# A change to a kernel

A Trainium2 kernel in Tile. Each change is traced through the code before it is run; then its result is given, and at the end why.

## The inputs

From the reference program:

~~~python
D_MODEL = 1024
BATCH = 1
SEQ = 1024
DEPTH = 1
D_RNN = D_MODEL
RNN_HEADS = 8
RNN_BLOCK = D_RNN // RNN_HEADS
RNN_CONV = 4
RG_C = 8.0
ATT_HEADS = 8
HEAD_DIM = 128
ATT_WIDTH = ATT_HEADS * HEAD_DIM
Q_BLOCK = 128
D_FF = 3 * D_MODEL
FFN_CONV = 3
EPS = 1e-6
IN_SPLITS = (D_RNN, D_RNN, ATT_WIDTH, ATT_WIDTH, ATT_WIDTH, D_MODEL, D_MODEL)
D_IN = sum(IN_SPLITS)
kernel_name = "hybrid_rglru_stickbreak_adaln_convffn"
_drawn_inputs = setup_inputs
def setup_inputs(seed: int = 0) -> dict:
    key = jax.random.key(seed)
    ks = jax.random.split(key, 24)
    n = jax.random.normal
    L, D = DEPTH, D_MODEL
    u = jax.random.uniform(ks[10], (L, D_RNN), minval=0.9, maxval=0.999)
    a0 = u ** (1.0 / RG_C)
    lam = jnp.log(a0) - jnp.log1p(-a0)
    return {
        "x": n(ks[0], (BATCH, SEQ, D), jnp.float32),
        "c": n(ks[1], (BATCH, D), jnp.float32),
        "ada_w": n(ks[2], (L, D, 6 * D), jnp.float32) * (0.5 * D ** -0.5),
        "ada_b": n(ks[3], (L, 6 * D), jnp.float32) * 0.01,
        "norm1_g": 1.0 + 0.05 * n(ks[4], (L, D), jnp.float32),
        "w_in": n(ks[5], (L, D, D_IN), jnp.float32) * D ** -0.5,
        "conv_w": n(ks[6], (L, RNN_CONV, D_RNN), jnp.float32) * RNN_CONV ** -0.5,
        "conv_b": n(ks[7], (L, D_RNN), jnp.float32) * 0.01,
        "rg_wa": n(ks[8], (L, RNN_HEADS, RNN_BLOCK, RNN_BLOCK), jnp.float32) * RNN_BLOCK ** -0.5,
        "rg_ba": n(ks[9], (L, D_RNN), jnp.float32) * 0.01,
        "rg_wx": n(ks[11], (L, RNN_HEADS, RNN_BLOCK, RNN_BLOCK), jnp.float32) * RNN_BLOCK ** -0.5,
        "rg_bx": n(ks[12], (L, D_RNN), jnp.float32) * 0.01,
        "rg_lambda": lam.astype(jnp.float32),
        "q_norm_g": 1.0 + 0.05 * n(ks[13], (L, HEAD_DIM), jnp.float32),
        "k_norm_g": 1.0 + 0.05 * n(ks[14], (L, HEAD_DIM), jnp.float32),
        "w_out": n(ks[15], (L, D, D), jnp.float32) * D ** -0.5,
        "norm2_g": 1.0 + 0.05 * n(ks[16], (L, D), jnp.float32),
        "ffn_up": n(ks[17], (L, D, 2 * D_FF), jnp.float32) * D ** -0.5,
        "ffn_conv_w": n(ks[18], (L, FFN_CONV, 2 * D_FF), jnp.float32) * FFN_CONV ** -0.5,
        "ffn_conv_b": n(ks[19], (L, 2 * D_FF), jnp.float32) * 0.01,
        "ffn_down": n(ks[20], (L, D_FF, D), jnp.float32) * D_FF ** -0.5,
    }
def setup_inputs(seed=0):
    import zlib
    import numpy as np
    out = dict(_drawn_inputs(seed))
    spreads = {}
    factors = {'ada_b': 2.856,
     'conv_b': 5.451,
     'rg_ba': 64.0,
     'rg_bx': 25.317,
     'q_norm_g': 8.0,
     'k_norm_g': 8.0,
     'ffn_conv_b': 8.0}
    for name, (base, spread) in spreads.items():
        noise = np.random.default_rng([zlib.crc32(name.encode()), seed]).standard_normal(out[name].shape)
        drawn = base * np.exp(spread * noise) if base else spread * noise
        out[name] = __import__('jax').numpy.asarray(drawn.astype(out[name].dtype))
    for name, factor in factors.items():
        out[name] = (out[name] * factor).astype(out[name].dtype)
    return out
~~~

## The kernel

This version passes the check below. Parts that the changes do not touch are left out, as marked.

~~~python
import math
from contextlib import ExitStack
import concourse.bass as bass
import concourse.tile as tile
from concourse import mybir
from concourse._compat import with_exitstack
from concourse.masks import make_identity
F32 = mybir.dt.float32
F32R = mybir.dt.float32r
I32 = mybir.dt.int32
BF16 = mybir.dt.bfloat16
AF = mybir.ActivationFunctionType
ALU = mybir.AluOpType
P = 128
S = 1024
D = 1024
NB = D // P
H2 = 512
HEADS = 8
DFF = 3072
NF = DFF // P
GRP = 6
EPS = 1e-6
RG_C = 8.0
COLS = [("g1", 8), ("cb", 8), ("ba", 8), ("bx", 8), ("lam", 8), ("g2", 8), ("gq", 1), ("gk", 1), ("cw", 32),
        ("ab", 48), ("fb", 48), ("fw", 144)]
BUFS = {"raw": 2, "wh": 4, "wl": 4, "pre": 4, "beta": 3, "sg": 4}
WHOLE = (5, 7)
AHEAD = 2000
@with_exitstack
def trunk(ctx, tc, x, x_t, c, cols, ada_t, w_in, rg_w, w_out, ffn_up, ffn_down, out):
# ... lines 32 to 38 left out
    cst = ctx.enter_context(tc.tile_pool(name="cst", bufs=1))
    A = ctx.enter_context(tc.tile_pool(name="A", bufs=32))
    B = ctx.enter_context(tc.tile_pool(name="B", bufs=8))
    W = ctx.enter_context(tc.tile_pool(name="W", bufs=2))
    def atile(name):
        return A.tile([P, H2], F32R, tag="a", name=name)
    def btile(name):
        return B.tile([P, S], F32, tag="b", name=name)
    def lo_of(out_, full, hi_):
        return tt(out=out_, in0=full, in1=hi_.bitcast(F32), op=ALU.subtract)
    ident = cst.tile([P, P], F32, name="ident")
    make_identity(nc, ident)
    sel = W.tile([P, 4, P], F32, tag="raw", name="sel").rearrange("p k m -> p (k m)")[:, :256].rearrange("p (a b) -> p a b", a=16)
# ... lines 52 to 54 left out
    selr = cst.tile([P, 16, 16], F32R, name="selr")
    nc.vector.tensor_copy(selr, sel)
    par = cst.tile([P, sum(k for _, k in COLS)], F32, name="par")
    nc.sync.dma_start(par, cols)
    mod = cst.tile([P, 48], F32, name="mod")
# ... lines 60 to 63 left out
    def col(name, j=0, k=1):
        return par[:, first[name] + j:first[name] + j + k]
    one = ExitStack()
    pp = one.enter_context(tc.tile_pool(name="m1p", bufs=1, space=bass.MemoryType.PSUM))
    cb = one.enter_context(tc.tile_pool(name="cb", bufs=1)).tile([P, D], F32, name="cb")
    gqs = cst.tile([P, 1], F32, name="gqs")
    def rsqrt(pool, src, p, n, scale, name):
        m = pool.tile([P, n], F32, tag="rs_m", name=name + "m", bufs=1)[:p]
        y = pool.tile([P, n], I32, tag="rs_y", name=name + "y", bufs=1)[:p]
        r = pool.tile([P, n], F32, tag="rs_r", name=name + "r", bufs=1)[:p]
        t = pool.tile([P, n], F32, tag="rs_t", name=name + "t", bufs=1)[:p]
# ... lines 75 to 78 left out
        for _ in range(3):
# ... lines 80 to 86 left out
    s1 = cst.tile([P, NB], F32, name="s1")
    s2 = cst.tile([P, NB], F32, name="s2")
    sp8 = cst.tile([P, NB], F32, name="sp8")
    nsp8 = cst.tile([P, NB], F32, name="nsp8")
    m1 = one.enter_context(tc.tile_pool(name="m1", bufs=1))
    def wsplit(w, j, n, name, ahead=AHEAD, lo_eng=None):
        kk = 4 // n
        parts = []
        with tc.high_priority(offset=ahead):
            for i in range(NB // kk):
                raw = W.tile([P, kk, n * P], F32, tag="raw", name=f"{name}r{i}", bufs=2)
                for b in range(n):
                    nc.sync.dma_start(raw[:, :, b * P:(b + 1) * P], w[j + b, :, kk * i:kk * i + kk, :])
                wh = W.tile([P, kk, n * P], F32R, tag="wh", name=f"{name}h{i}", bufs=4)
                wl = W.tile([P, kk, n * P], F32R, tag="wl", name=f"{name}l{i}", bufs=4)
                nc.scalar.copy(wh, raw)
                (lo_eng or nc.vector).tensor_tensor(out=wl, in0=raw, in1=wh.bitcast(F32), op=ALU.subtract)
                parts.append((wh, wl))
        return parts
    def dot(t, n):
        stt(out=t, in0=t, scalar=1.0, in1=cb, op0=ALU.mult, op1=ALU.mult, accum_out=mod[:, n:n + 1])
    def modulate(t, n):
        dot(t, n)
        tt(out=mod[:, n:n + 1], in0=mod[:, n:n + 1], in1=col("ab", n), op=ALU.add)
    def halves(t, hf):
        return t[:, hf * H2:(hf + 1) * H2]
    def gemm(acc, parts, hi, lo, hfs, ks=range(NB)):
        for k in ks:
            wh, wl = parts[k // 4]
            for i, (w, r) in enumerate(((wh, hi), (wh, lo), (wl, hi))):
                for hf in hfs:
                    mm(acc[hf], w[:, k % 4], r[k][hf], start=(k == 0 and i == 0), stop=(k == NB - 1 and i == 2))
    ab1 = cst.tile([P, NB], F32, name="ab1")
    nc.vector.tensor_scalar_add(ab1, col("ab", 8, 8), 1.0)
    ada_rows = ada_t.rearrange("(n p) k -> n p k", p=P)
    def load_modulation(j):
        if j == 0:
            both = m1.tile([P, 2, D], F32, tag="vh", name="ada0")
# ... lines 125 to 127 left out
        elif j % 3 < 2:
            both = m1.tile([P, 2, D], F32, tag=("vh", "vl")[j % 3], name=f"ada{j}")
            nc.sync.dma_start(both, ada_t.rearrange("(n p) k -> p n k", p=P)[:, j:j + 9:8, :])
            sh, sc = both[:, 0], both[:, 1]
        else:
            sh = m1.tile([P, D], F32, tag="ah", name=f"ada{j}", bufs=2)
            sc = m1.tile([P, D], F32, tag="al", name=f"ada{8 + j}", bufs=2)
# ... lines 135 to 137 left out
    def scale_shift(j, sc, sh):
        if j:
            dot(sc, 8 + j)
        dot(sh, j)
        stt(out=s1[:, j:j + 1], in0=mod[:, 8 + j:9 + j], scalar=ab1[:, j:j + 1], in1=col("g1", j),
            op0=ALU.add, op1=ALU.mult)
        return tt(out=mod[:, j:j + 1], in0=mod[:, j:j + 1], in1=col("ab", j), op=ALU.add)
    def first_split(comp, rtag, htag, ltag, eng):
        parts = []
        for i in range(2):
            raw = (W if rtag == "raw" else m1).tile([P, 4, P], F32, tag=rtag, name=f"w{comp}_0r{i}", bufs=BUFS[rtag])
            nc.sync.dma_start(raw, w_in[comp * NB, :, 4 * i:4 * i + 4, :])
            wh = (W if htag == "wh" else m1).tile([P, 4, P], F32R, tag=htag, name=f"w{comp}_0h{i}", bufs=BUFS[htag])
            wl = (W if ltag == "wl" else m1).tile([P, 4, P], F32R, tag=ltag, name=f"w{comp}_0l{i}", bufs=BUFS[ltag])
            nc.scalar.copy(wh, raw)
            eng.tensor_tensor(out=wl, in0=raw, in1=wh.bitcast(F32), op=ALU.subtract)
            parts.append((wh, wl))
        return parts
    R2 = 32 + NB
    tmp = m1.tile([P, H2], F32, tag="prr", name="sel2f", bufs=4)[:, :NB * R2].rearrange("p (a b) -> p a b", a=NB)
# ... lines 158 to 161 left out
    sel2 = m1.tile([P, H2], F32R, tag="prr", name="sel2", bufs=4)[:, :NB * R2].rearrange("p (a b) -> p a b", a=NB)
    nc.vector.tensor_copy(sel2, tmp)
    er = m1.tile([P, NB, P], F32R, tag="ada", name="er")[:R2]
# ... lines 165 to 167 left out
    eps = cst.tile([P, 1], F32, name="eps")
# ... lines 169 to 173 left out
    ada0 = load_modulation(0)
    first_w = {3: first_split(3, "raw", "wh", "wl", nc.gpsimd)}
    first_w[2] = first_split(2, "pre", "wh", "wl", nc.gpsimd)
    ada1 = load_modulation(1)
    first_w[6] = first_split(6, "pre", "beta", "sg", nc.gpsimd)
    st = pp.tile([P, H2], F32, tag="st", name="stx")[:R2, :P]
    with tc.high_priority(offset=AHEAD):
        for j in range(NB):
            sq = m1.tile([P, S], F32, tag="y", name=f"sq{j}", bufs=2)
# ... lines 183 to 186 left out
            else:
                sh = m1.tile([P, S], F32R, tag="ah", name=f"sh{j}", bufs=2)
                sl_ = m1.tile([P, S], F32R, tag="al", name=f"sl{j}", bufs=2)
# ... lines 190 to 196 left out
                terms = [(sel2, sh), (sel2, sl_)]
            for n, (sel_, s_) in enumerate(terms):
                for t in range(NB):
                    mm(st, sel_[:, t], s_[:, t * P:(t + 1) * P], start=(j + t + n == 0),
                       stop=(j == NB - 1 and t == NB - 1 and n == len(terms) - 1))
        dot(ada0[0], 8)
        def small(tag, dt=F32):
            return m1.tile([P, P], dt, tag=tag, name=f"x{tag}")[:R2]
# ... lines 205 to 215 left out
        rbs = m1.tile([P, S], F32, tag="y", name="rbs", bufs=2)
        rb = [pp.tile([P, H2], F32, tag=tag, name=f"rb{tag}") for tag in ("st", "py")]
# ... lines 218 to 223 left out
    first_acc = {comp: [pp.tile([P, H2], F32, tag=tag, name=f"acc{comp}_0_{hf}", bufs=2) for hf in range(2)]
# ... lines 225 to 246 left out
    tu = cst.tile([P, NB], F32, name="tu")
    ts_ = cst.tile([P, NB], F32, name="ts_")
    tz = cst.tile([P, NB], F32, name="tz")
# ... lines 250 to 266 left out
    dram = ctx.enter_context(tc.tile_pool(name="dr", bufs=1, space=bass.MemoryType.DRAM))
    ybd = dram.tile([HEADS, P, S], F32, name="ybd")
    gts = dram.tile([2, D], F32, name="gts")
    rkd = dram.tile([HEADS, S], F32, name="rkd")
    x2d = dram.tile([NB, P, D], F32, name="x2d")
    h2d = dram.tile([NB, P, H2], F32, name="h2d")
    yed = dram.tile([NF, P, S], F32, name="yed")
    td = dram.tile([NF, P, S], F32, name="td")
    def proj(comp, h, evac):
        parts = wsplit(w_in, comp * NB + h, 1, f"w{comp}_{h}") if h or comp not in first_acc else None
        for hf in range(2):
            if parts:
                acc = pp.tile([P, H2], F32, tag="acc", name=f"acc{comp}_{h}_{hf}", bufs=2)
                gemm({hf: acc}, parts, hi, lo, (hf,))
            else:
                acc = first_acc[comp][hf]
            with tc.high_priority(offset=AHEAD):
                evac(hf, acc)
    def pre(name):
        return m1.tile([P, H2], F32, tag="pre", name=name, bufs=4)
    def prr(name):
        return m1.tile([P, H2], F32R, tag="prr", name=name, bufs=4)
    def squares(st, base, hf, acc, nm):
        sh, sq, sl_ = prr(f"sh{nm}"), pre(f"sq{nm}"), prr(f"sl{nm}")
        act(sh, acc, AF.Square)
        act(sq, acc, AF.Square)
        lo_of(sl_, sq, sh)
        for s_ in (sh, sl_):
            for t in range(4):
                row = base + 4 * hf + t
                mm(st, selr[:, row], s_[:, t * P:(t + 1) * P], start=(row == 0 and s_ is sh),
                   stop=(row == 15 and s_ is sl_))
    def qk(h):
        st = pp.tile([P, H2], F32, tag="st", name=f"st{h}", bufs=1)[:16, :P]
        kg = [None, None]
        def evac_k(hf, acc):
            kg[hf] = pre(f"kg{h}_{hf}")
            act(kg[hf], acc, AF.Identity, scale=col("gk"))
            squares(st, 0, hf, acc, f"k{h}_{hf}")
        qh = B.tile([P, S], F32R, tag="b", name=f"qh{h}")
        ql = B.tile([P, S], F32R, tag="b", name=f"ql{h}")
        def evac_q(hf, acc):
            act(halves(qh, hf), acc, AF.Identity, scale=gqs)
            stt(out=halves(ql, hf), in0=acc, scalar=gqs, in1=halves(qh, hf).bitcast(F32),
                op0=ALU.mult, op1=ALU.subtract)
            squares(st, 8, hf, acc, f"q{h}_{hf}")
        proj(3, h, evac_k)
        proj(2, h, evac_q)
        with tc.high_priority(offset=AHEAD):
            r16 = rsqrt(m1, st, 16, P, 1.0 / P, f"r{h}")
            ptr = pp.tile([P, H2], F32, tag="st", name=f"rt{h}", bufs=1)[:, :16]
            nc.tensor.transpose(ptr, r16, ident[:16, :16])
            rkq = m1.tile([P, 24], F32, tag="rkq", name=f"rkq{h}", bufs=2)
# ... lines 320 to 322 left out
            kh = B.tile([P, S], F32R, tag="b", name=f"kh{h}")
            kl = B.tile([P, S], F32R, tag="b", name=f"kl{h}")
            for hf in range(2):
                rb = m1.tile([P, H2], F32, tag="prr", name=f"rb{h}_{hf}", bufs=4)
# ... lines 327 to 331 left out
    def values(h):
        parts = wsplit(w_in, 4 * NB + h, 2, f"wv{h}")
        vh = m1.tile([P, NB, 2 * P], F32R, tag="vh", name=f"vh{h}")
        vl = m1.tile([P, NB, 2 * P], F32R, tag="vl", name=f"vl{h}")
        for tq in range(4):
            hf = tq // 2
            acc = pp.tile([P, H2], F32, tag="acc", name=f"accv{h}_{tq}", bufs=2)
            for k in range(NB):
                wh, wl = parts[k // 2]
                for t in range(2):
                    ts_ = slice((tq % 2 * 2 + t) * P, (tq % 2 * 2 + t + 1) * P)
                    for i, (r, w) in enumerate(((hi, wh), (hi, wl), (lo, wh))):
                        mm(acc[:, t * 2 * P:(t + 1) * 2 * P], r[k][hf][:, ts_], w[:, k % 2],
                           start=(k == 0 and i == 0 and t == 0),
# ... lines 346 to 352 left out
    def attention(h, y, qh, ql, kh, kl, rkq, vt):
        vh, vl = vt
        d0 = (h % 2) * P
        for g in range(NB // 2):
            nslab = (2 * g + 5) // 4
            ah = [m1.tile([P, 4, 2, P], F32R, tag="ah", name=f"ah{h}_{g}_{i}", bufs=2) for i in range(nslab)]
            al = [m1.tile([P, 4, 2, P], F32R, tag="al", name=f"al{h}_{g}_{i}", bufs=2) for i in range(nslab)]
            for e in range(2):
# ... lines 361 to 364 left out
                for i in range((qb + 4) // 4 - 1, -1, -1):
# ... lines 366 to 368 left out
                    z = pp.tile([P, H2], F32, tag="z", name=f"z{h}_{qb}_{i}", bufs=2)
# ... lines 370 to 372 left out
                    beta = m1.tile([P, H2], F32, tag="beta", name=f"beta{h}_{qb}_{i}", bufs=3)
                    st = m1.tile([P, H2 + 1], F32, tag="st", name=f"stk{h}_{qb}_{i}", bufs=3)
# ... lines 375 to 391 left out
                    tp = pp.tile([P, H2], F32, tag="tp", name=f"tp{h}_{qb}_{i}", bufs=2)
# ... lines 393 to 397 left out
            ada = m1.tile([P, D], F32, tag="ada", name=f"ada{h}_{g}")
# ... lines 399 to 401 left out
            py = pp.tile([P, H2], F32, tag="py", name=f"py{h}_{g}", bufs=1)
            nkb = 2 * g + 2
            for kb in range(nkb):
                e0 = 1 if kb == 2 * g + 1 else 0
                for i, (vv, aa) in enumerate(((vh, ah), (vh, al), (vl, ah))):
                    mm(py[:, e0 * P:2 * P], vv[:, kb, d0:d0 + P], aa[kb // 4][:, kb % 4, e0:2],
                       start=(kb == 0 and i == 0), stop=(kb == nkb - 1 and i == 2))
            nc.scalar.copy(y[:, 2 * g * P:(2 * g + 2) * P], py[:, :2 * P])
    def gate_b(h):
        sg = []
        def evac_g(hf, acc):
            g = m1.tile([P, H2], F32, tag="sg", name=f"sg{h}_{hf}", bufs=4)
            act(g, acc, AF.Sigmoid)
            sg.append(g)
        proj(6, h, evac_g)
        return sg
    def gate_row(i):
        n = (16, 40)[i]
        ptr = pp.tile([P, H2], F32, tag="st", name=f"gt{i}p", bufs=1)[:NB, :P]
        nc.tensor.transpose(ptr, mod[:, n:n + 8], ident)
        row = m1.tile([P, P], F32, tag="rs_m", name=f"gt{i}r")[:NB]
        nc.vector.tensor_copy(row, ptr)
        nc.sync.dma_start(gts[i].rearrange("(t p) -> t p", p=P), row)
    for h in range(HEADS):
        y = m1.tile([P, S], F32, tag="y", name=f"yb{h}", bufs=2)
# ... lines 427 to 446 left out
    fps = banks.enter_context(tc.tile_pool(name="fps", bufs=2, space=bass.MemoryType.PSUM))
    def acc_tile(name):
        return fps.tile([P, S], F32, tag="acc", name=name, bufs=3)
    m3 = ctx.enter_context(tc.tile_pool(name="m3", bufs=2, side="right"))
    wo = [[None, None] for _ in range(NB)]
    with ExitStack() as both:
        wo1 = both.enter_context(tc.tile_pool(name="wo1", bufs=1))
        def wo_rows(k, tags=None):
            h_, l_ = [], []
            for hf in range(2):
                raw = W.tile([P, H2], F32, tag="raw", name=f"wor{k}_{hf}", bufs=2)
                nc.sync.dma_start(raw, w_out[k * P:(k + 1) * P, hf * H2:(hf + 1) * H2])
                for lst, nm in ((h_, "h"), (l_, "l")):
                    if tags:
                        tag, n = tags[len(h_) + len(l_)]
                        lst.append(m2.tile([P, H2], F32R, tag=tag, name=f"wo{nm}{k}_{hf}", bufs=n))
                    else:
                        lst.append(wo1.tile([P, H2], F32R, tag=f"wo{nm}{k}_{hf}", name=f"wo{nm}{k}_{hf}"))
                nc.scalar.copy(h_[hf], raw)
                lo_of(l_[hf], raw, h_[hf])
            wo[k] = (h_, l_)
        m2 = both.enter_context(tc.tile_pool(name="m2", bufs=2))
        def proj2(comp, h):
            parts = wsplit(w_in, comp * NB + h, 1, f"w{comp}_{h}")
            acc = acc_tile(f"acc{comp}_{h}")
            gemm([halves(acc, 0), halves(acc, 1)], parts, hi, lo, (0, 1))
            return acc
        def t2(tag, h, hf, dt=F32, bufs=2):
            return m2.tile([P, H2], dt, tag=tag, name=f"{tag}{h}_{hf}", bufs=bufs)
        order = [None]
        def act_next(*args, **kw):
            with tc.issue_after(order[0]) if order[0] is not None else ExitStack():
                order[0] = act(*args, **kw).ins
        def lru_head(h):
            acc = proj2(0, h)
            raw = m2.tile([P, 2, P], F32, tag="rg", name=f"rg{h}")
            nc.sync.dma_start(raw, rg_w[h])
            gh = m2.tile([P, 2, P], F32R, tag="rgh", name=f"rgh{h}")
            gl = m2.tile([P, 2, P], F32R, tag="rgl", name=f"rgl{h}")
            nc.scalar.copy(gh, raw)
            lo_of(gl, raw, gh)
            xcs = []
            with tc.high_priority(offset=AHEAD):
                for hf in range(2):
                    o = hf * H2
                    xc = t2("xc", h, hf)
                    act(xc, acc[:, o:o + H2], AF.Identity, bias=col("cb", h), scale=col("cw", 3 * NB + h))
                    for d in (1, 2, 3):
                        i0 = max(0, d - o)
                        stt(out=xc[:, i0:], in0=acc[:, o + i0 - d:o + H2 - d], scalar=col("cw", (3 - d) * NB + h),
                            in1=xc[:, i0:], op0=ALU.mult, op1=ALU.add)
                    xcs.append(xc)
            rs, is_ = [], []
            for hf in range(2):
                xh, xl = t2("xh", h, hf, F32R, 1), t2("xl", h, hf, F32R, 1)
                nc.gpsimd.tensor_scalar(out=xh, in0=xcs[hf], scalar1=1.0, scalar2=None, op0=ALU.mult)
                lo_of(xl, xcs[hf], xh)
                for i, (b, nm, lst) in enumerate((("ba", "r", rs), ("bx", "i", is_))):
                    pg = fps.tile([P, H2], F32, tag="px", name=f"pg{h}_{hf}_{b}", bufs=2)
                    mm(pg, gh[:, i], xh, start=True, stop=False)
                    mm(pg, gh[:, i], xl, start=False, stop=False)
                    mm(pg, gl[:, i], xh, start=False, stop=True)
                    dst = t2(nm, h, hf)
                    act_next(dst, pg, AF.Sigmoid, bias=col(b, h))
                    lst.append(dst)
            ths = []
            for hf in range(2):
                th = t2("th", h, hf)
                act_next(th, rs[hf], AF.Tanh, scale=sp8[:, h:h + 1])
                tt(out=is_[hf], in0=is_[hf], in1=xcs[hf], op=ALU.mult)
                ths.append(th)
            return rs, is_, ths
        def lru_tail(h, rs, is_, ths):
            as_, hs = [], []
            for hf in range(2):
                a, th = t2("aa", h, hf), ths[hf]
                act_next(a, rs[hf], AF.Exp, scale=nsp8[:, h:h + 1])
                act(rs[hf], a, AF.Square)
                stt(out=th, in0=rs[hf], scalar=1.0, in1=th, op0=ALU.add, op1=ALU.mult)
                as_.append(a)
            for hf in range(2):
                act_next(ths[hf], ths[hf], AF.Sqrt)
                tt(out=is_[hf], in0=is_[hf], in1=ths[hf], op=ALU.mult)
                y = t2("hs", h, hf)
                nc.vector.tensor_tensor_scan(out=y, data0=as_[hf], data1=is_[hf],
                                             initial=0.0 if hf == 0 else hs[0][:, H2 - 1:H2],
                                             op0=ALU.mult, op1=ALU.add)
                hs.append(y)
            return hs
        def gate(comp, h, func):
            acc = proj2(comp, h)
            gs = []
            for hf in range(2):
                gs.append(t2(f"gate{comp}", h, hf))
                with tc.high_priority(offset=AHEAD):
                    act_next(gs[hf], halves(acc, hf), func)
            return gs
        gt1 = wo1.tile([P, D], F32, name="gt1", bufs=1)
        nc.sync.dma_start(gt1, gts[0:1].broadcast_to((P, D)))
        for h in range(HEADS):
            mix.append(btile(f"mix{h}"))
            nc.sync.dma_start(mix[h], ybd[h])
            head = lru_head(h)
            gelu = gate(1, h, AF.Gelu_apprx_tanh)
            hs = lru_tail(h, *head)
            ga = gate(5, h, AF.Sigmoid) if h >= len(early_ga) else [halves(early_ga[h], hf) for hf in range(2)]
            for g in (gelu, ga):
                for hf in range(2):
                    tt(out=hs[hf], in0=hs[hf], in1=g[hf], op=ALU.mult)
            for hf in range(2):
                tt(out=halves(mix[h], hf), in0=halves(mix[h], hf), in1=hs[hf], op=ALU.add)
            if 2 <= h < 6:
                wo_rows(h - 2)
        mh = [[None, None] for _ in range(NB)]
        ml = [[None, None] for _ in range(NB)]
        for hf in range(2):
            for k in range(NB):
                mh[k][hf] = atile(f"mh{k}_{hf}")
                ml[k][hf] = atile(f"ml{k}_{hf}")
                nc.scalar.copy(mh[k][hf], halves(mix[k], hf))
                lo_of(ml[k][hf], halves(mix[k], hf), mh[k][hf])
                if hf == 0 and k < 4:
                    wo_rows(4 + k, [(("xh", 1), ("xl", 1), ("xc", 2), ("xc", 2)), (("r", 2), ("r", 2), ("th", 2), ("th", 2)),
                                    (("i", 2), ("i", 2), ("aa", 2), ("aa", 2)),
                                    (("gate1", 2), ("gate1", 2), ("gate5", 2), ("gate5", 2))][k])
        x2 = []
        def out_block(t):
            hf, ts_ = t // 4, slice((t % 4) * P, (t % 4 + 1) * P)
            xt = btile(f"x2_{t}")
            nc.sync.dma_start(xt, x[t * P:(t + 1) * P, :])
            acc = acc_tile(f"ao{t}")
            for k in range(NB):
                wh, wl = wo[k]
                for i, (m, w) in enumerate(((mh, wh), (mh, wl), (ml, wh))):
                    for nf in range(2):
                        mm(halves(acc, nf), m[k][hf][:, ts_], w[nf],
                           start=(k == 0 and i == 0), stop=(k == NB - 1 and i == 2))
            for nf in range(2):
                og = m2.tile([P, H2], F32, tag="hs", name=f"og{t}_{nf}")
                tt(out=og, in0=halves(acc, nf), in1=halves(gt1, nf), op=ALU.mult)
                tt(out=halves(xt, nf), in0=og, in1=halves(xt, nf), op=ALU.add)
            x2.append(xt)
            nc.sync.dma_start(x2d[t], xt)
            junk = m2.tile([P, D], BF16, tag="hs", name=f"junk2_{t}")
            ss = m3.tile([P, 1], F32, tag="ss", name=f"ss2_{t}")
            act(junk, xt, AF.Square, accum_out=ss)
            r2 = rsqrt(m3, ss, P, 1, 1.0 / D, f"r2_{t}")
            act(xt, xt, AF.Identity, scale=r2)
        def normed(hf, j, dsts):
            px = fps.tile([P, H2], F32, tag="px", name=f"px2{hf}_{j}", bufs=2)
            for u in range(4):
                nc.tensor.transpose(px[:, u * P:(u + 1) * P], x2[4 * hf + u][:, j * P:(j + 1) * P], ident)
            for dst in dsts:
                act(dst, px, AF.Identity, bias=mod[:, 24 + j:25 + j], scale=s2[:, j:j + 1])
        Bm = {n: ([None] * 4, [None] * 4) for n in range(1, 8)}
        for t in range(4):
            out_block(t)
        for n, j0 in ((1, 0), (2, 4)):
            for i in range(4):
                h_, l_ = atile(f"b{n}h{i}"), atile(f"b{n}l{i}")
                hn = m3.tile([P, H2], F32, tag="hn", name=f"hn0_{j0 + i}", bufs=3)
                normed(0, j0 + i, (hn, h_))
                lo_of(l_, hn, h_)
                nc.sync.dma_start(h2d[j0 + i], hn)
                Bm[n][0][i], Bm[n][1][i] = h_, l_
        def in_turn(tag, name, dt, n_w, n_f, count={}):
            n = count[tag] = count.get(tag, -1) + 1
            if n % (n_w + n_f) < n_w:
                return W.tile([P, H2], dt, tag=tag, name=name, bufs=n_w)
            return F.tile([P, H2], dt, tag=tag, name=name, bufs=n_f)
        def part_tiles(f, n):
            if n == 5:
                return [F.tile([P, H2], F32R, tag=f"x1{a}", name=f"u{a}{f}_5", bufs=2) for a in "hl"]
            return [in_turn(f"w{a}", f"u{a}{f}_{n}", F32R, 4, 1) for a in "hl"]
        def split(full, h_, l_):
            nc.scalar.copy(h_, full)
            lo_of(l_, full, h_)
        EARLY = 6
        ups, ys, cs, raw, banks_of = {}, {}, {}, {}, {}
        def piece(f, row, half):
            return ffn_up[f + NF * row, :, 4 * half:4 * half + 4, :]
        def blk(t):
            return t.rearrange("p (k m) -> p k m", k=4)
        def parts_of(f, n, key):
            h_, l_ = part_tiles(f, n)
            split(raw[f, key], h_, l_)
            ups[f, n] = h_, l_
        def early_weights(f, n):
            t = raw[f, n] = W.tile([P, H2], F32, tag="raw", name=f"e{n}_{f}", bufs=2)
            nc.sync.dma_start(blk(t), piece(f, 0, n - 1))
            parts_of(f, n, n)
        for f in range(2):
            for n in (1, 2):
                early_weights(f, n)
        for t in range(4, NB):
            out_block(t)
    banks.close()
    H = ctx.enter_context(tc.tile_pool(name="H", bufs=24, reuse_waits="tile"))
    F = ctx.enter_context(tc.tile_pool(name="F", bufs=1, reuse_waits="tile"))
    fps = banks.enter_context(tc.tile_pool(name="ups", bufs=2, space=bass.MemoryType.PSUM, reuse_waits="tile"))
    def bank_tile(name):
        return fps.tile([P, H2], F32, tag="q", name=name, bufs=6)
    def htile(name, dt=F32R):
        return H.tile([P, H2], dt, tag="h", name=name)
    RAWS = {"R": 3, "Q": 2, "a": 1, "d": 2}
    def load(f, key, row, half):
        raw[f, key] = F.tile([P, H2], F32, tag=f"raw{key}", name=f"{key}{f}", bufs=RAWS[key])
        nc.sync.dma_start(blk(raw[f, key]), piece(f, row, half))
    def add(f, key, row, half):
        nc.gpsimd.dma_start(blk(raw[f, key]), piece(f, row, half), accum_op=ALU.add)
    def x1(f):
        parts_of(f, 5, "R")
        add(f, "R", 0, 0)
    def x2_(f):
        parts_of(f, 6, "R")
        add(f, "R", 0, 1)
    def x3(f):
        parts_of(f, 7, "Q")
    def x4(f):
        parts_of(f, 3, "R")
    def a11(f):
        parts_of(f, 1, "Q")
        add(f, "Q", 1, 0)
    def a12(f):
        parts_of(f, 2, "a")
    def a22(f):
        parts_of(f, 4, "d")
    def load_r(f):
        load(f, "R", 1, 0)
        add(f, "R", 1, 1)
    def load_q(f):
        load(f, "Q", 0, 0)
        if f < EARLY:
            add(f, "Q", 1, 0)
    def load_a(f):
        if f >= EARLY:
            load(f, "a", 0, 1)
    def load_d(f):
        load(f, "d", 1, 1)
    def product(bank, f, n, first, last):
        w = ups.pop((f, n))
        for k in range(4):
            ks = slice(k * P, (k + 1) * P)
            for i, (a, b) in enumerate(((0, 0), (0, 1), (1, 0))):
                mm(bank, w[a][:, ks], Bm[n][b][k], start=(first and k == 0 and i == 0),
                   stop=(last and k == 3 and i == 2), skip_group_check=True)
    def early(f, n):
        if n == 1:
            banks_of[f] = bank_tile(f"e1_{f}"), F.tile([P, S], F32, tag="es", name=f"es{f}", bufs=3)
            product(banks_of[f][0], f, 1, True, True)
            nc.scalar.copy(halves(banks_of[f][1], 1), banks_of[f][0])
        else:
            es, bank = banks_of.pop(f)[1], bank_tile(f"e2_{f}")
            product(bank, f, 2, True, True)
            tt(out=halves(es, 0), in0=bank, in1=halves(es, 1), op=ALU.add)
            nc.sync.dma_start(yed[f], es)
    def conv_steps(f):
        if f < 0:
            return [[]] * 5
        def taps(i, d):
            j, y = ((f, ys[f][0]), (NF + f, ys[f][1]))[i]
            if d == 0:
                cs[f, i] = btile(f"c{j}")
                act(cs[f, i], y, AF.Identity, bias=col("fb", j), scale=col("fw", 2 * 48 + j))
            else:
                stt(out=cs[f, i][:, d:], in0=y[:, :S - d], scalar=col("fw", (2 - d) * 48 + j), in1=cs[f, i][:, d:],
                    op0=ALU.mult, op1=ALU.add)
        def gate():
            act(cs[f, 0], cs[f, 0], AF.Gelu_apprx_tanh)
        def finish():
            tt(out=cs[f, 0], in0=cs[f, 0], in1=cs[f, 1], op=ALU.mult)
            nc.sync.dma_start(td[f], cs[f, 0])
        return [[lambda: taps(0, 0), lambda: taps(0, 1)], [lambda: taps(0, 2), lambda: taps(1, 0)],
                [lambda: taps(1, 1)], [gate, lambda: taps(1, 2)], [finish]]
    def begin(f):
        if f >= NF:
            return
        bx = bank_tile(f"bx{f}")
        if f < EARLY:
            yg = btile(f"yg{f}")
            nc.sync.dma_start(yg, yed[f])
            product(bx, f, 6, True, False)
            yv = F.tile([P, S], F32, tag="es", name=f"yv{f}", bufs=3)
            tt(out=halves(yv, 0), in0=bx, in1=halves(yg, 1), op=ALU.add)
        else:
            yg, yv = btile(f"yg{f}"), None
            product(bx, f, 1, True, False)
            nc.scalar.copy(halves(yg, 1), bx)
        begun[f] = bx, yg, yv
    def up(f, extra={}):
        is_early = f < EARLY
        bx, yg, yv = begun.pop(f)
        if yv is None:
            yv = btile(f"yv{f}")
        ys[f] = yg, yv
        p1, u, v = halves(yg, 1), halves(yv, 0), halves(yv, 1)
        by = bank_tile(f"by{f}")
        conv_ = conv_steps(f - 1)
        if not is_early:
            order = (7, 6, 2, 5, 0, 3, 4)
            todo = {1: [(a12, f)], 2: [(load_q, f + 2)], 3: [(a11, f + 1)], 4: [(x4, f), (x1, f + 1)],
                    5: [(a22, f), (load_r, f + 3), (load_a, f + 1)], 6: [(x3, f + 1), (load_d, f + 1)], 7: [(x2_, f + 1)]}
            conv_ = dict(enumerate(conv_, 1))
        else:
            order = (7, 5, 0, 3, 4)
            if f + 1 < EARLY:
                todo = {1: [(x2_, f + 1)], 2: [(x4, f)], 3: [(a22, f)] + [(x1, f + 2)] * (f + 2 < EARLY), 4: [], 5: [(x3, f + 1)]}
            else:
                todo = {1: [(a11, f + 1)], 2: [(x4, f), (x1, f + 1)], 3: [(a22, f)], 4: [(x3, f + 1)], 5: [(x2_, f + 1)]}
            todo[2] = todo[2] + [(load_q, f + 2)]
            todo[3] = todo[3] + [(load_r, f + 3), (load_a, f + 1)]
            todo[4] = todo[4] + [(load_d, f + 1)]
            conv_ = dict(enumerate(conv_, 1))
        def total(dst, bank):
            if is_early:
                tt(out=dst, in0=bank, in1=p1, op=ALU.add)
            else:
                nc.scalar.copy(dst, bank)
        for slot, n in enumerate(order, 1):
            if n == 7:
                product(by, f, 7, True, False)
            elif n == 6:
                product(bx, f, 6, False, False)
            elif n == 2:
                bz = bank_tile(f"bz{f}")
                product(bz, f, 2, True, True)
            elif n == 5:
                product(bx, f, 5, False, False)
            elif n == 0:
                begin(f + 1)
            elif n == 3:
                product(bx, f, 3, False, True)
            elif n == 4:
                product(by, f, 4, False, True)
            for do, g in todo.get(slot, ()):
                if g < NF:
                    do(g)
            if n == 6:
                total(u, bx)
            elif n == 2:
                tt(out=halves(yg, 0), in0=bz, in1=p1, op=ALU.add)
            elif n == 5:
                total(v, bx)
                tt(out=v, in0=by, in1=v, op=ALU.subtract)
            elif n == 3:
                total(p1, bx)
            elif n == 4:
                tt(out=u, in0=by, in1=u, op=ALU.subtract)
            for do in conv_.get(slot, ()):
                do()
            for do in extra.get(slot, ()):
                do()
    begun = {}
    b11, b12, b22 = ([htile(f"n{n}_{i}", F32) for i in range(4)] for n in (11, 12, 22))
    b21 = [F.tile([P, H2], F32, tag="raw", name=f"n21_{i}", bufs=4) for i in range(4)]
    def keep(n, i, full, tile_):
        Bm[n][0][i], Bm[n][1][i] = tile_(f"b{n}h{i}"), tile_(f"b{n}l{i}")
        split(full, Bm[n][0][i], Bm[n][1][i])
    with tc.high_priority(offset=AHEAD):
        for i in range(4):
            nc.sync.dma_start(b11[i], h2d[i])
            nc.sync.dma_start(b21[i], h2d[4 + i])
        for f in range(3):
            load_r(f)
    t3 = [None] * 4
    def second_half(i):
        normed(1, i, (b12[i],))
        normed(1, 4 + i, (b22[i],))
        t3[i] = m3.tile([P, H2], F32, tag="hn", name=f"t3_{i}", bufs=3)
        tt(out=t3[i], in0=b12[i], in1=b22[i], op=ALU.subtract)
        tt(out=b12[i], in0=b11[i], in1=b12[i], op=ALU.subtract)
        tt(out=b11[i], in0=t3[i], in1=b11[i], op=ALU.subtract)
        nc.gpsimd.dma_start(b21[i], b11[i], accum_op=ALU.add)
    def early_part(q):
        if q < 2 * EARLY:
            early_weights(q // 2, q % 2 + 1)
    plan = {3: [lambda: keep(7, 0, t3[0], htile)], 4: [lambda: keep(7, 1, t3[1], htile)],
            5: [lambda: keep(7, 2, t3[2], htile), lambda: x1(0)],
            6: [lambda: keep(7, 3, t3[3], htile), lambda: keep(6, 0, b11[0], atile), lambda: keep(6, 1, b11[1], atile)],
            7: [lambda: keep(6, 2, b11[2], atile), lambda: keep(6, 3, b11[3], atile), lambda: keep(5, 0, b12[0], atile)],
            8: [lambda: keep(5, 1, b12[1], atile), lambda: x2_(0), lambda: load_q(0)],
            9: [lambda: keep(5, 2, b12[2], atile), lambda: keep(5, 3, b12[3], atile), lambda: load_d(0), lambda: x1(1)],
            10: [lambda: keep(3, 0, b22[0], htile), lambda: keep(3, 1, b22[1], htile), lambda: x3(0), lambda: load_q(1)],
            11: [lambda: keep(3, 2, b22[2], htile), lambda: keep(3, 3, b22[3], htile), lambda: keep(4, 0, b21[0], htile),
                 lambda: keep(4, 1, b21[1], htile)],
            12: [lambda: keep(4, 2, b21[2], htile), lambda: keep(4, 3, b21[3], htile)]}
    with tc.manual_schedule():
        for s_ in range(2 * EARLY + 1):
            if s_ < 2 * EARLY:
                early(s_ // 2, s_ % 2 + 1)
                early_part(s_ + 4)
            else:
                begin(0)
            if 2 <= s_ < 6:
                second_half(s_ - 2)
            for do in plan.get(s_, ()):
                do()
        for f in range(NF - 1):
            up(f)
        dparts, draws = {}, {}
        gt2 = F.tile([P, D], F32, tag="es", name="gt2", bufs=3)
        nc.sync.dma_start(gt2, gts[1:2].broadcast_to((P, D)))
        def down_load(f, part):
            t = in_turn("raw", f"dn{f}_{part}", F32, 2, 4)
            hf = part % 2
            if part < 2:
                nc.sync.dma_start(t, td[f][:, hf * H2:(hf + 1) * H2])
            else:
                nc.sync.dma_start(t, ffn_down[f * P:(f + 1) * P, hf * H2:(hf + 1) * H2])
                nc.gpsimd.tensor_tensor(out=t, in0=t, in1=halves(gt2, hf), op=ALU.mult)
            draws[f, part] = t
        def down_part(f, part):
            place = f % 7
            tile_ = htile if place in (1, 5, 6) else atile
            dparts[f, part] = tile_(f"d{part}h{f}"), tile_(f"d{part}l{f}")
            split(draws.pop((f, part)), *dparts[f, part])
        todo = [(f, part) for f in range(NF) for part in (0, 2, 3, 1)]
        at = [0, 0]
        def prepare(n, upto):
            for _ in range(n):
                if at[1] == len(todo) or todo[at[1]][0] >= upto:
                    return
                while at[0] < min(at[1] + 6, len(todo)):
                    down_load(*todo[at[0]])
                    at[0] += 1
                down_part(*todo[at[1]])
                at[1] += 1
        up(NF - 1, {1: [lambda: prepare(2, 1)], 2: [lambda: prepare(2, 1)], 3: [lambda: prepare(1, 2)],
                    4: [lambda: prepare(1, 2)], 5: [lambda: prepare(2, 2)], 6: [lambda: prepare(4, 3)],
                    7: [lambda: prepare(4, 4)]})
        banks.close()
        fps = ctx.enter_context(tc.tile_pool(name="dps", bufs=4, space=bass.MemoryType.PSUM, reuse_waits="tile"))
        last_conv = conv_steps(NF - 1)
        def load_x2(ts_of):
            for t in ts_of:
                x2[t] = btile(f"x3_{t}")
                nc.sync.dma_start(x2[t], x2d[t])
        def block_of(acc, t, f, nfs, first, last):
            hf, ts_ = t // 4, slice((t % 4) * P, (t % 4 + 1) * P)
            for i, (a, w) in enumerate(((0, 0), (0, 1), (1, 0))):
                for nf in nfs:
                    mm(halves(acc, nf), dparts[f, hf][a][:, ts_], dparts[f, 2 + nf][w], start=(first and i == 0),
                       stop=(last and i == 2))
        for g0 in range(0, NF, GRP):
            final = g0 + GRP == NF
            for hf in range(2):
                ts_of = range(4 * hf, 4 * hf + 4)
                accs = {t: fps.tile([P, S], F32, tag="d", name=f"ad{t}_{g0}", bufs=4) for t in ts_of}
                def close(t, cs_, acc):
                    tt(out=x2[t][:, cs_], in0=acc[:, cs_], in1=x2[t][:, cs_], op=ALU.add)
                    if final:
                        nc.sync.dma_start(out[t * P:(t + 1) * P, cs_], x2[t][:, cs_])
                if final and hf:
                    for t in ts_of:
                        for nfs in ((0, 1),) if t < NB - 2 else ((0,), (1,)):
                            for i in range(GRP):
                                block_of(accs[t], t, g0 + i, nfs, i == 0, i == GRP - 1)
                            close(t, slice(nfs[0] * H2, (nfs[-1] + 1) * H2), accs[t])
                else:
                    for i in range(GRP):
                        if g0 == 0 and hf and i == 0:
                            load_x2(ts_of)
                        for t in ts_of:
                            block_of(accs[t], t, g0 + i, (0, 1), i == 0, i == GRP - 1)
                            if i == GRP - 1:
                                close(t, slice(0, S), accs[t])
                        if g0 + hf == 0:
                            prepare(4, GRP + 1)
                            for do in last_conv[i - 1] if i else ():
                                do()
                            if i == 4:
                                load_x2(ts_of)
                        elif hf == 1:
                            prepare(4, g0 + GRP + 2 + i)
                        elif i == 0:
                            prepare(4, g0 + GRP + 1)
def lay_out(inputs):
    import numpy as np
    def blocks(w):
        return w.reshape(NB, P, -1, P).transpose(2, 1, 0, 3)
    i = {name: np.asarray(a) for name, a in inputs.items()}
    names = {"g1": "norm1_g", "cb": "conv_b", "ba": "rg_ba", "bx": "rg_bx", "lam": "rg_lambda", "g2": "norm2_g",
             "gq": "q_norm_g", "gk": "k_norm_g", "cw": "conv_w", "ab": "ada_b", "fb": "ffn_conv_b", "fw": "ffn_conv_w"}
    x = i["x"][0]
    laid = {
        "x": x,
        "x_t": x.T,
        "c": i["c"],
        "cols": np.concatenate([i[names[n]].reshape(k, P) for n, k in COLS]).T,
        "ada_t": i["ada_w"][0].T,
        "w_in": blocks(i["w_in"][0]),
        "rg_w": np.stack([i["rg_wa"][0], i["rg_wx"][0]], axis=2),
        "w_out": i["w_out"][0],
        "ffn_up": blocks(i["ffn_up"][0]),
        "ffn_down": i["ffn_down"][0],
    }
    return {name: np.ascontiguousarray(a) for name, a in laid.items()}
def kernel(**inputs):
    import concourse.bacc as bacc
    from concourse.bass_utils import run_bass_kernel_spmd
    nc = bacc.Bacc("TRN2", target_bir_lowering=False, num_devices=1, dynamic_dma_scratch_size=2048)
    arrays, args = {}, []
    for name, a in lay_out(inputs).items():
        arrays[f"in_{name}_dram"] = a
        args.append(nc.dram_tensor(f"in_{name}_dram", a.shape, mybir.dt.from_np(a.dtype), kind="ExternalInput").ap())
    args.append(nc.dram_tensor("out_0_dram", (1, S, D), F32, kind="ExternalOutput").ap())
    with tile.TileContext(nc, schedule_with_timeline_sim=True) as tc:
        trunk(tc, *args)
    r = run_bass_kernel_spmd(nc, [arrays], core_ids=[0])
    return r.results[0]["out_0_dram"]
~~~

## The check

Each version is built for the chip and then run in the instruction-level simulator with its race detector on. The run must end, and the outputs must be finite and agree with the reference within bounds. A version can fail by a data race, a semaphore race, a deadlock, NaN or inf, wrong values, a read of memory that it has not written, or a refusal by the build. The simulator fills memory that was never written with NaN and refuses most reads of bytes that still belong to an earlier tile. Tile gives a tile its slot at its first write; tiles of one tag take their slots in the order in which the code first writes them, while other ready work may be reordered; a deadlock over slots is found when the kernel is built. The race detector takes semaphore waits and drains, with what follows from them, as order. Queue order serves between TensorE's matmuls and transposes, except in the row-tile case below; on another engine it does not order a compute instruction's write after an earlier compute instruction's read, whatever the distance. It also counts as data races, when nothing orders them, two engines on one PSUM bank and 32-partition quadrant, reads included; two matmuls from different row tiles of one tiling mode into one bank and quadrant; and two Pool instructions in which different Q7 cores both read or both write the same 16 partitions, the cores being counted from each operand's start partition. A wait on an engine's compute instruction covers its earlier compute instructions. Most reads of SBUF or PSUM bytes last written under another tensor's name are refused, padding included.

## Change 1, to the kernel above

~~~diff
--- before.py
+++ after.py
@@ -631,13 +631,15 @@
             h_, l_ = part_tiles(f, n)
             split(raw[f, key], h_, l_)
             ups[f, n] = h_, l_
-        def early_weights(f, n):
-            t = raw[f, n] = W.tile([P, H2], F32, tag="raw", name=f"e{n}_{f}", bufs=2)
+        def early_load(f, n, t):
+            raw[f, n] = t
             nc.sync.dma_start(blk(t), piece(f, 0, n - 1))
-            parts_of(f, n, n)
+        def w_raw(name):
+            return W.tile([P, H2], F32, tag="raw", name=name, bufs=2)
         for f in range(2):
             for n in (1, 2):
-                early_weights(f, n)
+                early_load(f, n, w_raw(f"e{n}_{f}"))
+                parts_of(f, n, n)
         for t in range(4, NB):
             out_block(t)
     banks.close()
@@ -803,9 +805,14 @@
         Bm[n][0][i], Bm[n][1][i] = tile_(f"b{n}h{i}"), tile_(f"b{n}l{i}")
         split(full, Bm[n][0][i], Bm[n][1][i])
     with tc.high_priority(offset=AHEAD):
-        for i in range(4):
-            nc.sync.dma_start(b11[i], h2d[i])
-            nc.sync.dma_start(b21[i], h2d[4 + i])
+        for q, key in enumerate(("Q", "Q", "a", "d", "d"), 4):
+            early_load(q // 2, q % 2 + 1, F.tile([P, H2], F32, tag=f"raw{key}", name=f"e{q}", bufs=RAWS[key]))
+            if q % 2:
+                for j in (q - 5, q - 4):
+                    nc.sync.dma_start(b11[j], h2d[j])
+                    nc.sync.dma_start(b21[j], h2d[4 + j])
+        for q in (9, 10):
+            early_load(q // 2, q % 2 + 1, w_raw(f"e{q}"))
         for f in range(3):
             load_r(f)
     t3 = [None] * 4
@@ -819,7 +826,10 @@
         nc.gpsimd.dma_start(b21[i], b11[i], accum_op=ALU.add)
     def early_part(q):
         if q < 2 * EARLY:
-            early_weights(q // 2, q % 2 + 1)
+            f, n = q // 2, q % 2 + 1
+            parts_of(f, n, n)
+            if q == 6:
+                early_load(5, 2, F.tile([P, H2], F32, tag="rawa", name="e11", bufs=RAWS["a"]))
     plan = {3: [lambda: keep(7, 0, t3[0], htile)], 4: [lambda: keep(7, 1, t3[1], htile)],
             5: [lambda: keep(7, 2, t3[2], htile), lambda: x1(0)],
             6: [lambda: keep(7, 3, t3[3], htile), lambda: keep(6, 0, b11[0], atile), lambda: keep(6, 1, b11[1], atile)],
~~~

### Trace

1. The diff, hunk by hunk.
- Hunk 1 splits `early_weights` into `early_load(f, n, t)` (sets `raw[f, n]`, issues the DMA) and `w_raw` (pool W, tag "raw", `bufs=2`). The loop over f = 0, 1 calls load, then `parts_of`.
- Hunk 2 adds seven loads before the manual schedule: e4..e8 in pool F (tags rawQ, rawQ, rawa, rawd, rawd), e9 and e10 in W "raw". It moves the `b11`/`b21` loads from `h2d` under `if q % 2`.
- Hunk 3 makes `early_part(q)` split only (tags wh/wl through `in_turn`), and at q = 6 loads e11 into F "rawa".

2. Hunk 1 emits, for (0,1), (0,2), (1,1), (1,2), the tile, the DMA of `piece(f, 0, n - 1)` and the split, in the old order. W "raw" stays at `bufs=2`. Nothing differs for these four pieces.

3. Do the new indices reach the right pieces? `early_load(q // 2, q % 2 + 1, ...)` gives:
- q = 4: (2,1); q = 5: (2,2); q = 6: (3,1); q = 7: (3,2); q = 8: (4,1).
- q = 9: (4,2); q = 10: (5,1); e11: explicit (5,2).
`early_part(s_ + 4)` for s_ = 0..7 calls `parts_of(f, n, n)` for q = 4..11 and reads `raw[f, n]` under those same integer keys. These keys do not clash with "R", "Q", "a", "d". e11 is set at s_ = 2 and read at s_ = 7. All eight entries exist before use.

4. Are `b11` and `b21` fully loaded? The odd q among 4..8 are 5 and 7. At q = 5, j runs over (0, 1); at q = 7, over (2, 3). So `b11[0..3]` receive `h2d[0..3]` and `b21[0..3]` receive `h2d[4..7]`, the blocks stored by `nc.sync.dma_start(h2d[j0 + i], hn)`. The first readers are in `second_half(0)` at s_ = 2, later in the code. All eight loads are present once.

5. Legality and shape. Every new tile is `[P, H2]` F32; `blk(t)` is [128, 4, 128], matching `ffn_up[f, :, 4*half:4*half+4, :]`. The loads are plain fp32 copies from DRAM to SBUF on the sync queue, with no cast or accumulate. `RAWS` is defined before the hunk, and each tag is given `bufs=RAWS[key]`, the count that `load` uses. No tag or slot is added, so SBUF space does not grow.

6. Tag rawQ, 2 slots. First writes in code order: e4, e5, Q0 (`load_q(0)`, s_ = 8), Q1 (s_ = 10), Q2 in `up(0)`. e4 is read by the split at s_ = 0 and e5 at s_ = 1. Can Q0 wait on something later than itself? It needs the slot of e4, whose readers `nc.scalar.copy(h_, full)` and `lo_of(l_, full, h_)` stand eight trips earlier. Q1 takes the slot of e5 likewise. From Q2 on the rotation is the earlier one.

7. Tag rawa, 1 slot. Order: e6, e11, then `load_a(6)` in `up(5)`, since `if f >= EARLY` skips smaller f. e11 is issued directly after `parts_of(3, 1, 1)`, the split of e6, so its DMA waits for that copy and subtract. Does that split depend on a sync DMA queued behind e11? It needs e6, loaded earlier, and a wh/wl slot. `in_turn(..., 4, 1)` gives counts 0..3 to W for q = 0..3, count 4 to F (q = 4), counts 5..8 to W (q = 5..8), count 9 to F. The parts of q = 6 therefore follow those of q = 1 in W, consumed by `early(0, 2)` at s_ = 1; parts of q = 0, 1 are both consumed by then. That precedes s_ = 2 in the code. The sync DMAs behind e11 (`yed[1]` at s_ = 3 onward) feed nothing in that chain, so no cycle forms.

8. Tag rawd, 2 slots. Order: e7, e8, then `load_d(0)` at s_ = 9. e7 is split at s_ = 3, e8 at s_ = 4. d0 finds a released slot, and `load_d(1)` in `up(0)` takes the other.

9. W "raw", 2 slots. Order: e1_0, e2_0, e1_1, e2_1, e9, e10. e9 and e10 wait for the splits of (1,1) and (1,2), issued before `out_block(4)`. They are held until s_ = 5 and s_ = 6. Does anything between need W "raw"? `early_part` no longer allocates there. The next user is `in_turn("raw", f"dn{f}_{part}", F32, 2, 4)` in `up(NF - 1)`. Its alternation count is kept apart and starts at 0 as before. The long hold blocks no one.

10. Could the early, high-priority loads stall the sync queue? F and H are opened after the `both` block closes, so e4..e8 may sit on bytes that m2 or wo1 used until `out_block(7)`. Those readers depend on the `x` loads of `out_block(4..7)`, all earlier in the code. Each new tile's first access is its own full DMA write, so no read meets bytes under another name. The pools carry `reuse_waits="tile"`. What is printed is that each slot's next writer follows the previous tile's last reader in code order (steps 6 to 9), which is what a release wait needs.

11. Neighbours and removed waits. ScalarE and VectorE run the same splits at the same places in the manual schedule; their inputs now arrive from DMAs outside that block. Each read of `raw[f, n]` is a read-after-write on a named tile, which Tile orders by semaphore. The Trainium skill, "DMA: Bandwidth & Descriptors", warns that completion is not first-in first-out per issuing engine and that in-flight DMAs sharing a semaphore can meet a wait early. Here 7 + 8 + 3 = 18 sync loads are issued together, against 11 before. The kernel writes no semaphore by hand in the printed lines, so no printed wait can be met by the wrong increment. The removed in-loop loads took with them waits on W "raw" slots for their own tiles. The Pool accumulates `add(f, "R", 1, 1)` and the one into `b21[i]` keep their tiles and their preceding loads.

12. PSUM banks, `start`/`stop` flags and the `in_turn` counts for wh/wl are untouched, because `parts_of` is called the same number of times in the same order. The products read the same weight values.

13. Weighing. No step reaches a certain fault. The riskiest new access is the DMA into e11, which reuses the single rawa slot of e6 inside the manual schedule; it is closed by `parts_of(f, n, n)` standing directly before `if q == 6:`. A slot deadlock at build or a missed reuse wait remains a small possibility. The forecast is that the version passes.

Verdict before the run: it passes the check (chance of passing: 85 in 100).

### Result

The version passed the check.

## Why change 1 passed

A near version read memory that it had not written, or went out of bounds:

~~~text
RuntimeError: Attempt to read data for sbuf tensor n11_2_9546 (id: 1369) accessed memory that's potentially conflicting with
  - woh3_0_8128 (line 464, id: 1114)
~~~

From that version to this one:

~~~diff
--- before.py
+++ after.py
@@ -809,6 +809,5 @@
             early_load(q // 2, q % 2 + 1, F.tile([P, H2], F32, tag=f"raw{key}", name=f"e{q}", bufs=RAWS[key]))
             if q % 2:
-                i = (q - 5) * 2
-                for j in (i, i + 1)[:4 - i]:
+                for j in (q - 5, q - 4):
                     nc.sync.dma_start(b11[j], h2d[j])
                     nc.sync.dma_start(b21[j], h2d[4 + j])
~~~

The change moves the `h2d` loads out of `for i in range(4)` into the loop over q, under `if q % 2:`. That is where coverage could most easily be lost. The deciding rule comes from the code and the check: before most reads of a tile, those of `b11` and `b21` here included, its bytes need a write under its own name. Only q = 5 and q = 7 are odd, and `for j in (q - 5, q - 4):` gives (0, 1) and (2, 3), so all four `b11` and all four `b21` tiles are loaded.

The near version had `i = (q - 5) * 2` and `(i, i + 1)[:4 - i]`. At q = 5, i is 0 and j runs over (0, 1). At q = 7, i is 4, the slice is `[:0]`, and nothing is loaded. `b11[2]`, `b11[3]`, `b21[2]` and `b21[3]` get no load, so nothing writes them before their first read.

The message names `n11_2_9546`, which is `b11[2]`. Its first reader in the code is `tt(out=b12[i], in0=b11[i], in1=b12[i], op=ALU.subtract)` in `second_half(2)`, likely the refused instruction. The bytes conflict with `woh3_0_8128`, a `w_out` tile of pool `wo1`, which closed before pool H opened. In the passing version the DMA from `h2d[2]` writes the tile first. The chip was not run.

The trace in hindsight. The forecast was right. Step 4 decided it, by counting j as (0, 1) and (2, 3); step 13 named e11 as the riskiest access instead, while the near version broke at the `h2d` indices.

Step 11 is false in "their inputs now arrive from DMAs outside that block": e11 is loaded inside the manual schedule, under `if q == 6:`. Its counts of 18 and 11 sync loads are right for the block, though the loads need not be in flight together.

Step 10 rested on `reuse_waits="tile"`, whose meaning is not printed. The result settles, for the build and the simulator, that no slot deadlock forms on rawa, rawQ, rawd or W "raw" and that no reuse wait is missing.

To carry over. When loads of a list of tiles are folded into another loop under a condition such as `if q % 2:`, list the index values of every trip and confirm that each tile of the list is written once before its first reader.
